# A change to a kernel

A Trainium2 kernel in raw Bass. Each change is traced through the code before it is run; then its result is given, and at the end why.

## The inputs

From the reference program:

~~~python
D_MODEL = 1024
BATCH = 1
SEQ = 256
DEPTH = 2
HEAD_DIM = 64
MIX_WIDTH = D_MODEL
N_HEADS_A = (MIX_WIDTH // 2) // (2 * HEAD_DIM)
DV_A = 2 * HEAD_DIM
N_HEADS_B = (MIX_WIDTH // 2) // HEAD_DIM
DILATED_PATTERNS = ((128, 1), (512, 4), (2048, 16))
N_HEADS_C = (MIX_WIDTH // 2) // HEAD_DIM
MOBA_BLOCK = 256
MOBA_TOPK = 3
MOBA_Q_CHUNK = 16
N_HEADS_D = (MIX_WIDTH // 2) // HEAD_DIM
FORGET_BIAS_INIT = 4.0
Q_BLOCK = 128
NUM_BUCKETS = 32
MAX_DISTANCE = 128
N_BIAS_HEADS = max(N_HEADS_A + N_HEADS_B, N_HEADS_C)
D_FF = -(-8 * D_MODEL // (3 * 256)) * 256
LN_EPS = 1e-5
DEEPNORM_ALPHA = (2 * DEPTH) ** 0.25
DEEPNORM_BETA = (8 * DEPTH) ** -0.25
ATTN_SCALE = HEAD_DIM ** -0.5
AB_SIZES = [N_HEADS_A * 2 * HEAD_DIM, N_HEADS_A * 2 * HEAD_DIM, N_HEADS_A * DV_A,
            N_HEADS_B * HEAD_DIM, N_HEADS_B * HEAD_DIM, N_HEADS_B * HEAD_DIM]
CD_SIZES = [N_HEADS_C * HEAD_DIM] * 3 + [N_HEADS_D * HEAD_DIM] * 3 + [N_HEADS_D]
IN_AB = sum(AB_SIZES)
def setup_inputs(seed=0):
    out = dict(first_inputs(seed))
    for name, value in second_inputs(seed + 1).items():
        if name != "x":
            out[name + "_2"] = value
    return out
def setup_inputs(seed=0):
    import zlib
    import numpy as np
    out = dict(_drawn_inputs(seed))
    spreads = {}
    factors = {'b_ada': 2.987,
     'diff_subln_g': 8.0,
     'forget_b': 24.696,
     'ssd_conv_b_2': 3.359,
     's5_a_re_2': 64.0,
     's5_b_re_2': 2.892,
     's5_b_im_2': 2.887,
     's5_c_re_2': 2.883,
     's5_c_im_2': 2.886,
     's5_b_glu_2': 8.0,
     'attn_q_norm_2': 8.0,
     'attn_k_norm_2': 8.0,
     'attn_rel_bias_2': 8.0,
     'pool_scale_2': 3.12}
    for name, (base, spread) in spreads.items():
        noise = np.random.default_rng([zlib.crc32(name.encode()), seed]).standard_normal(out[name].shape)
        drawn = base * np.exp(spread * noise) if base else spread * noise
        out[name] = jnp.asarray(drawn.astype(out[name].dtype))
    for name, factor in factors.items():
        out[name] = (out[name] * factor).astype(out[name].dtype)
    return out
~~~

## The kernel

This version passes the check below. Parts that the changes do not touch are left out, as marked.

~~~python
from contextlib import ExitStack
import numpy as np
import concourse.bass as bass
from concourse import mybir
F32 = mybir.dt.float32
F32R = mybir.dt.float32r
BF16 = mybir.dt.bfloat16
ACT = mybir.ActivationFunctionType
ALU = mybir.AluOpType
AX = mybir.AxisListType
P = 128
T = 256
TT = T // P
D = 1024
KC = D // P
# ... lines 16 to 38 left out
TR = {n: i for i, n in enumerate(["ab", "o_ab", "ff0", "cd", "o_cd", "ff1", "f1a", "even", "o_even", "f2a", "f1b",
# ... lines 40 to 42 left out
LO0 = USED0 = EVAC0 = 3
C_FF1, C_MIX, C_FF2, C_CONVB, C_CONVW, C_SSDN, C_GLUB, C_PSCALE, C_S5D, C_SUBLN, C_QN, C_KN = (
    0, 16, 32, 48, 56, 88, 92, 96, 100, 104, 105, 106)
NCOL = 107
# ... lines 47 to 61 left out
    add = np.stack([causal] * 4 + [dilated] * 8 + [causal] * 8).astype(np.float32)
# ... lines 63 to 68 left out
def build_program(nc, a, out):
    ctx = ExitStack()
    with ctx:
# ... lines 72 to 75 left out
        bank = [ctx.enter_context(nc.psum_tensor(f"bank{i}", [P, 512], F32)) for i in range(8)]
# ... lines 77 to 80 left out
        t32 = sb("t32", [P, KC, T])
        hH = sb("hH", [P, KC, T], F32R)
        hL = sb("hL", [P, KC, T], F32R)
        mix = sb("mix", [P, 10368])
# ... lines 85 to 87 left out
        ident = sb("ident", [P, P])
        ones = sb("ones", [P, P])
        zeros = sb("zeros", [P, 640], BF16)
        cols = sb("cols", [P, NCOL])
        colC = sb("colC", [P, 48])
        adaC = sb("adaC", [P, 2, 32])
        lower = sb("lower", [P, P])
        upper = sb("upper", [P, P])
        silc = sb("silc", [P, KC])
# ... lines 97 to 103 left out
        rowR = sb("rowR", [P, T])
# ... lines 105 to 113 left out
        qT = carve(mix, 0, KC, T)
        kT = carve(mix, 2048, KC, T)
        v = carve(mix, 4096, TT, D)
        bias = carve(mix, 6144, 12, T)
        sW = carve(mix, 9216, 2, 384)
        sil = carve(mix, 0, TT, UC)
        act = carve(mix, 512, TT, UC)
        tF = carve(mix, 1024, KC, T)
        ada_raw = carve(late, 0, 2, KC * 512)
# ... lines 123 to 129 stand in the diff
              "odd": (carve(late, 4096, 512), carve(late, 4608, 256))}
        late_acc = [carve(mix, at, 512) for at in (3072, 3584, 8192, 8704)]
        ada_b = carve(late, 9216, 2, 512)
        first_b = gate1[:].rearrange("p a (b c) -> p (a b) c", c=512)
        raw_full = [sem(f"raw_full{i}") for i in range(RING)]
        ada_full = [sem(f"ada_full{i}") for i in range(2)]
        hi_ready, lo_ready, unit_used = sem("hi_ready"), sem("lo_ready"), sem("unit_used")
        proj_evac = sem("proj_evac")
        ada_step = [sem(f"ada_step{i}") for i in range(2)]
        ada_mm = [sem(f"ada_mm{i}") for i in range(2)]
        ada_out = [sem(f"ada_out{i}") for i in range(2)]
        nat_ready, tr_done, t32_ready, t32_odd, th_ready, tl_ready = (
            sem(s) for s in ("nat_ready", "tr_done", "t32_ready", "t32_odd", "th_ready", "tl_ready"))
# ... lines 143 to 151 left out
        setup_in, toep_out, toep_in, out_done = (sem(s) for s in ("setup_in", "toep_out", "toep_in", "out_done"))
        events = {}
        def ev(name):
            if name not in events:
                events[name] = sem("e_" + name)
            return events[name]
# ... lines 158 to 183 left out
        def toep_tile(row, heads):
            return bass.AP(toep, row * TOEP, [[1, P], [TOEP, heads], [1, T]])
# ... lines 186 to 192 left out
        PAIR0 = {"ab": 0, "cd": 8, "odd": 16}
        def copies(name, p):
            return {"ab": p if p <= 4 else 2 * p - 4, "cd": 12 + 2 * p, "odd": 28 + 2 * p}[name]
        def shared_values(name, p):
            return name == "ab" and p < 4
# ... lines 198 to 204 stand in the diff
        SUM_BANK = {n: (4, 5, 6, 7) if n in ("o_ab", "o_cd") else (0, 1, 4, 5) if n == "o_even" else (0, 1, 2, 3) for n in SUMS}
        O_BANK = (4, 5, 0, 1)
        BUSY = {"ff0": (5, 9), "cd": (2, 5), "ff1": (5, 9), "f1a": (2, 9), "even": (0, 6)}
        BUSY_BANK = {n: 4 if n in ("ff0", "ff1") else 0 for n in TR}
# ... lines 209 to 218 left out
        ones_col = ones[:, 0:1]
# ... lines 220 to 226 left out
        lam = carve(small, 64, 8)
# ... lines 228 to 231 left out
        neg_lam = small[:, 138:139]
# ... lines 233 to 240 left out
        SET = 6144
        rows = mix[0:NCOL, SET:SET + P]
# ... lines 243 to 486 left out
        def even_act(act_e, A, step, split_py, row_copy, upper_part):
# ... lines 488 to 490 left out
            def first_tap(k):
                act_e.wait_ge(proj_evac, u0 + k + 1 + EVAC0)
                for c in (2 * k, 2 * k + 1):
                    last = A(xbcT[:, c, :], xpad[:, c, 0:T], ACT.Identity, scale=cols[:, C_CONVW + c:C_CONVW + c + 1],
                             bias=cols[:, C_CONVB + c:C_CONVB + c + 1])
# ... lines 496 to 592 left out
        def even_dve(dve, step, split_py, lower_part):
            TTn, TS, STT = dve.tensor_tensor, dve.tensor_scalar, dve.scalar_tensor_tensor
# ... lines 595 to 843 left out
        def odd_act(act_e, A, step, split_py, row_copy, pair_probs, pair_copy, pair_out, pair_direct):
# ... lines 845 to 878 left out
            for g, c in enumerate((2, 3, 6, 7)):
                last = A(t32[:, c, :], bank[6 + g // 2][:, (g % 2) * T:(g % 2) * T + T], ACT.Copy,
                         scale=cols[:, C_PSCALE + g:C_PSCALE + g + 1])
# ... lines 882 to 905 left out
        def odd_dve(dve, step, split_py, pair_maxima, pair_normalise, lower_parked, lower_direct):
            TTn, TS = dve.tensor_tensor, dve.tensor_scalar
# ... lines 908 to 992 left out
        def _(sp):
            def unit(slot, n, src):
                sp.wait_ge(lo_ready, n + (LO0 - RING + 1))
                dst, half = raw[:, slot, :].rearrange("p (k c) -> p k c", k=src.shape[1]), src.shape[1] // 2
                for k in (0, half):
                    sp.dma_start(dst[:, k:k + half, :], src[:, k:k + half, :]).then_inc(raw_full[slot], 16)
# ... lines 999 to 1006 left out
            def straight(name, units, first=0):
                for u, src in enumerate(units[first:], first):
                    n = START[name] + u
                    unit(n % RING, n, src)
            def ffn(name):
                wg, g0, wu, u0, wd = ffn_w[name]
                n0 = START[name]
                def gate_up(slot, n, half, c0):
                    sp.wait_ge(lo_ready, n + (LO0 - RING + 1))
                    dst = raw[:, slot, :].rearrange("p (k c) -> p k c", c=2 * UC)
                    for at, w, first in ((0, wg, g0), (UC, wu, u0)):
                        src = w[D // 2 * half:D // 2 * half + D // 2, bass.ds(c0 + first, UC)].rearrange("(k p) c -> p k c", p=P)
                        sp.dma_start(dst[:, :, at:at + UC], src).then_inc(raw_full[slot], 16)
                gate_up(n0 % RING, n0, 0, 0)
                gate_up((n0 + 1) % RING, n0 + 1, 1, 0)
                with sp.Fori(1, FC - 1) as i:
                    n = i * 3 + (n0 - 1)
                    gate_up((n0 + 2) % RING, n, 0, i * UC)
                    gate_up((n0 + 3) % RING, n + 1, 1, i * UC)
                    unit((n0 + 4) % RING, n + 2, row_unit(wd, i * UC - UC))
                gate_up((n0 + 29) % RING, n0 + 29, 0, FF - UC)
# ... lines 1028 to 1053 stand in the diff
            straight("o_cd", [row_unit(o_w["o_cd"], UC * u) for u in range(4)])
            ffn("ff1")
            ffn("f1a")
            straight("even", [col_unit(a["even_w_in_2"][0], c) for c in EVEN_COLS])
            straight("o_even", [row_unit(o_w["o_even"], UC * u) for u in range(4)])
            ffn("f2a")
            ffn("f1b")
            straight("odd", [col_unit(a["odd_w_in_2"][0], c) for c in ODD_COLS])
            straight("o_odd", [row_unit(o_w["o_odd"], UC * u) for u in (2, 3, 0, 1)])
            ffn("f2b")
            for n, (tt, h) in enumerate(((0, 0), (0, 1), (1, 0), (1, 1))):
                c = slice(512 * h, 512 * h + 512)
                sp.wait_ge(ev("x_final"), n + 1)
                sp.dma_start(out[0][P * tt:P * tt + P, c], x[:, tt, c]).then_inc(out_done, 16)
            sp.wait_ge(out_done, 64)
        @block.gpsimd
        def _(pool):
# ... lines 1071 to 1073 left out
            def ada(l, slot, c0, used):
                pool.wait_ge(ada_step[slot], used)
                pool.dma_start(ada_b[0:1, slot, :], a["b_ada"][l:l + 1, bass.ds(c0, 512)]).then_inc(ada_full[slot], 16)
                pool.dma_start(ada_raw[:, slot, :].rearrange("p (k c) -> p k c", k=KC),
                               a["w_ada"][l][:, bass.ds(c0, 512)].rearrange("(k p) c -> p k c", p=P))\
                    .then_inc(ada_full[slot], 16)
            def late_halves(l, c0, used):
                rows = ada_raw[:, 1, :].rearrange("p (k c) -> p k c", k=KC)
                src = a["w_ada"][l][:, bass.ds(c0, 512)].rearrange("(k p) c -> p k c", p=P)
                pool.wait_ge(ada_step[1], used + 44)
                pool.dma_start(ada_b[0:1, 1, :], a["b_ada"][l:l + 1, bass.ds(c0, 512)]).then_inc(ada_full[1], 16)
                pool.dma_start(rows[:, 0:KC // 2, :], src[:, 0:KC // 2, :]).then_inc(ada_full[1], 16)
                pool.wait_ge(ada_step[1], used + 48)
                pool.dma_start(rows[:, KC // 2:KC, :], src[:, KC // 2:KC, :]).then_inc(ev("late_half"), 16)
# ... lines 1088 to 1097 left out
            load(upper[:], a["k_upper"])
            pool.wait_ge(ev("toep_rows"), 2)
            pool.dma_start(toep.ap()[0:20, :], toepA).then_inc(toep_out, 16)
# ... lines 1101 to 1110 stand in the diff
            ada(0, 1, 3584, 24)
            ada(0, 0, 2560, 24)
            ada(0, 1, 4096, 32)
# ... lines 1114 to 1118 left out
            def load_ln(l, n):
                pool.dma_start(lnv[:, 0, :], a["ln_g"][l, n:n + 1, :].to_broadcast([P, D])).then_inc(ln_loaded, 16)
                pool.dma_start(lnv[:, 1, :], a["ln_b"][l, n:n + 1, :].to_broadcast([P, D])).then_inc(ln_loaded, 16)
            for l in range(2):
                pool.wait_ge(nat_ready, 2 * TR[("o_ab", "o_cd")[l]] + 2)
# ... lines 1124 to 1126 left out
                if l == 0:
                    pool.dma_start(bias[:, 0:8, :], toep_tile(12, 8)).then_inc(toep_in, 16)
# ... lines 1129 to 1238 left out
        def _(act_e):
# ... lines 1240 to 1247 left out
            def split_py(n):
                split(n % RING, n, n // RING + 1)
            def ada_evac(slot, cnt, gdst=None, cdst=None, b=None):
                act_e.wait_ge(ada_mm[slot], cnt + 2)
                if gdst is not None:
                    A(gdst, bank[b or 7][:], ACT.Copy, bias=1.0).then_inc(ada_out[slot], 1)
                else:
                    A(cdst, bank[b or (0, 3)[slot]][:, 0:4], ACT.Copy).then_inc(ada_out[slot], 1)
            def upper_part(name, g):
                if name in T32_ODD and g % 2:
                    act_e.wait_ge(t32_odd, T32_ODD[name] + g // 2 + 1)
                else:
                    act_e.wait_ge(t32_ready, T32[name] + (g // 2 if name in T32_ODD else g) + 1)
                A(hH[:, 2 * g:2 * g + 2, :], t32[:, 2 * g:2 * g + 2, :], ACT.Copy).then_inc(th_ready, 1)
# ... lines 1262 to 1290 left out
            def transposed(name, scale=None, offset=0.0, groups=4, direct=False):
                for g in range(groups):
                    if not direct:
                        if g % 2 == 0:
                            act_e.wait_ge(tr_done, TRD[name] + g + 2)
                            for c in (2 * g + 2, 2 * g + 3):
                                last = A(t32[:, c, :], bank[TURN_BANK[name][1 + g]][:, (c % 2) * T:(c % 2) * T + T], ACT.Identity,
                                         scale=scale(c), bias=offset(c) if offset else 0.0)
                            last.then_inc(t32_odd, 1)
                        upper_part(name, g)
                        continue
                    act_e.wait_ge(tr_done, TRD[name] + g + 1)
                    order = backwards if name == "o_odd" else blocks
                    for c in (2 * g, 2 * g + 1):
                        last = A(blocks(hH[:, c, :]), order(bank[TURN_BANK[name][g]][:, (c % 2) * T:(c % 2) * T + T]), ACT.Copy,
                                 scale=scale(c) if scale else 1.0)
                    last.then_inc(th_ready, 1)
            def mixer(name, o, l):
# ... lines 1309 to 1319 left out
                def upper_turned(g):
                    act_e.wait_ge(tr_done, TRD[o] + g + 1)
                    for c in (2 * g, 2 * g + 1):
                        last = A(blocks(hH[:, c, :] if g else aH[:, c, :]), backwards(bank[O_BANK[g]][:, (c % 2) * T:(c % 2) * T + T]), ACT.Copy,
                                 scale=cols[:, C_SUBLN:C_SUBLN + 1])
# ... lines 1325 to 1501 left out
            def normed_piece(name, e, tt, half):
                g = 2 * tt + half
                act_e.wait_ge(tr_done, TRD[name] + g + 1)
                for k in range(4):
                    c = 4 * half + k
                    last = A(tF[:, c, tt * P:tt * P + P], bank[TURN_BANK[name][g]][:, k * P:k * P + P], ACT.Identity,
                             scale=lnS[:, e, c:c + 1], bias=lnS[:, e, 8 + c:9 + c])
# ... lines 1509 to 1529 left out
            def rms_pieces(name, early):
                for tt in range(TT):
                    square(name, tt)
                    for half in range(2):
                        act_e.wait_ge(t32_ready, T32[name] + 2 * tt + half + 1)
                        upper_piece(tt, half)
                    split_py(early if tt == 0 else START[name] + 2)
            def square(name, tt):
                if name == "f1a":
                    act_e.wait_ge(ev("x_done"), 7 + tt)
                else:
                    act_e.wait_ge(nat_ready, 2 * TR[name] + tt + 1)
                step(A(junk, x[:, tt, :], ACT.Square, scale=1.0 / 32.0, accum_out=xss[:, tt:tt + 1]))
                A(std[:, tt:tt + 1], xss[:, tt:tt + 1], ACT.Sqrt, bias=eps_rms).then_inc(ssq_ready, 1)
            def rms_turned(name, scale, direct):
                square(name, 0)
                split_py(START[name] + 1)
                transposed(name, scale, direct=direct)
                square(name, 1)
                split_py(START[name] + 2)
            def row_copy(name):
                act_e.wait_ge(row_mm, ROW[name] + 1)
                A(rowR[:], bank[7][:, T:2 * T], ACT.Copy).then_inc(row_ready, 1)
# ... lines 1553 to 1563 stand in the diff
                            (C_GLUB, a["s5_b_glu_2"]), (C_PSCALE, a["pool_scale_2"]), (C_SUBLN, a["diff_subln_g"])):
                n = int(np.prod(src.shape)) // P
                load(rows[at:at + n, :], src.rearrange("a (k p) -> (a k) p", p=P))
            load(rows[C_S5D:C_S5D + 4, :], a["s5_d_2"][0].rearrange("(m g) i -> m (g i)", m=4))
            for at, src in ((C_QN, a["attn_q_norm_2"]), (C_KN, a["attn_k_norm_2"])):
                load(rows[at:at + 1, 0:HD], src)
                load(rows[at:at + 1, HD:P], src)
            load(rowC[0:16, :], a["s5_a_re_2"][0].rearrange("(n g) p -> n (g p)", g=2))
            load(rowC[16:32, :], a["s5_a_im_2"][0].rearrange("(n g) p -> n (g p)", g=2))
# ... lines 1573 to 1590 stand in the diff
            for l, (p, o, f) in enumerate((("ab", "o_ab", "ff0"), ("cd", "o_cd", "ff1"))):
                joined = lambda at, e: (lambda c: lnS[:, e, at + c:at + c + 1])
                if l == 1:
# ... lines 1594 to 1598 left out
                if l == 0:
                    root(1, 0)
                    root(1, 1)
                    act_e.wait_ge(ada_mm[1], 15)
                    A(adaC[:, 1, 16:32], bank[1][:, 0:16], ACT.Copy).then_inc(ada_out[1], 1)
# ... lines 1604 to 1625 left out
        def _(dve):
            step = Chain(dve, v_step)
            TTn, TS, STT = dve.tensor_tensor, dve.tensor_scalar, dve.scalar_tensor_tensor
            def split(slot, n):
# ... lines 1630 to 1632 left out
                TTn(wL[:, slot, :], raw[:, slot, :], wH[:, slot, :].bitcast(F32), ALU.subtract).then_inc(lo_ready, 1)
            def split_py(n):
                split(n % RING, n)
            def split_quarters(n):
                dve.wait_ge(hi_ready, n + 1)
# ... lines 1638 to 1659 stand in the diff
                    dve.wait_ge(ada_mm[slot], cnt + 1)
                acc = ada_acc[:, slot, :]
                for k in range(lo, hi):
                    if (slot, cnt, k) == (1, 5, 4):
                        dve.wait_ge(ev("late_half"), 16)
                    if k:
                        dve.wait_ge(ada_step[slot], cnt * 8 + k)
                    STT(acc, ada_raw[:, slot, 512 * k:512 * k + 512], silc[:, k:k + 1], ada_b[:, slot, :] if k == 0 else acc,
                        ALU.mult, ALU.add).then_inc(ada_step[slot], 1)
            def late_half(b, half, held=None):
                if half:
                    dve.wait_ge(ev("late_half"), b * 16 + 32)
                else:
                    dve.wait_ge(ada_full[1], b * 32 + 160)
                    if held is None:
                        dve.wait_ge(ada_mm[1], b + 7)
                acc = ada_acc[:, 1, :] if held is None else held
                for k in range(4 * half, 4 * half + 4):
                    if k:
                        dve.wait_ge(ada_step[1], b * 8 + (48 + k))
                    STT(acc, ada_raw[:, 1, 512 * k:512 * k + 512], silc[:, k:k + 1], ada_b[:, 1, :] if k == 0 else acc,
                        ALU.mult, ALU.add).then_inc(ada_step[1], 1)
            def lower_part(r, g):
                dve.wait_ge(th_ready, 4 * r + g + 1)
                TTn(hL[:, 2 * g:2 * g + 2, :], t32[:, 2 * g:2 * g + 2, :], hH[:, 2 * g:2 * g + 2, :].bitcast(F32),
                    ALU.subtract).then_inc(tl_ready, 1)
            def transposed(name, scale=None, offset=None, whole=True, groups=4, direct=False):
                r, base = TR[name], TRD[name]
                if direct:
                    for g in range(groups):
                        dve.wait_ge(th_ready, 4 * r + g + 1)
                        for c in (2 * g, 2 * g + 1):
                            src, upper_c = bank[TURN_BANK[name][g]][:, (c % 2) * T:(c % 2) * T + T], hH[:, c, :].bitcast(F32)
                            if scale:
                                last = STT(hL[:, c, :], src, scale(c), upper_c, ALU.mult, ALU.subtract)
                            else:
                                last = TTn(blocks(hL[:, c, :]), backwards(src), blocks(upper_c), ALU.subtract)
                        last.then_inc(tl_ready, 1)
                    return
                if whole:
                    dve.wait_ge(tr_done, base + groups)
                for g in range(groups):
                    if g % 2 and groups == 4:
                        lower_part(r, g - 1)
                        continue
                    dve.wait_ge(tr_done, base + g + 1)
                    for c in (2 * g, 2 * g + 1):
                        src, dst = bank[TURN_BANK[name][g]][:, (c % 2) * T:(c % 2) * T + T], t32[:, c, :]
                        sc = scale(c) if scale else None
                        if offset:
                            last = TS(dst, src, sc, offset(c), ALU.mult, ALU.add)
                        elif sc is not None:
                            last = TS(dst, src, sc, None, ALU.mult)
                        else:
                            last = dve.tensor_copy(dst, src)
                    last.then_inc(t32_ready, 1)
                    if g:
                        lower_part(r, g - 1)
                lower_part(r, groups - 1)
            def pair_maxima(name, p, banks):
# ... lines 1720 to 1723 left out
                for m, (_, _, _, _, b, _) in enumerate(HEADS[name][2 * p:2 * p + 2]):
# ... lines 1725 to 1728 left out
                    for tt, (lo, hi, bb) in enumerate(((0, 128, b0), (128, 384, b1))):
                        last = dve.tensor_tensor_reduce(out=sW[:, m, lo:hi], in0=bank[banks[m]][:, lo:hi], in1=bb,
                                                        scale=-1.0, scalar=3.0e38, op0=ALU.add, op1=ALU.min,
# ... lines 1732 to 1751 left out
            def mixer(name, o, l):
                n0, G0 = START[name], PAIR0[name]
                def lower_turned(g):
                    dve.wait_ge(th_ready, 4 * TR[o] + g + 1)
# ... lines 1756 to 1763 left out
                def forget(s):
                    if s == 1:
# ... lines 1766 to 1769 left out
                        STT(F8[0], F8[1], -1.0, F8[1], ALU.mult, ALU.min).then_inc(ev("fd_abs"), 1)
                        dve.memset(diag[:, 0, :], 0.0)
                        step(dve.tensor_copy(diag[:, 1, :], lower[:]))
                    elif s == 3:
                        dve.wait_ge(ev("fd_ln"), 1)
                        step(STT(F8[2], F8[1], 0.0, F8[0], ALU.max, ALU.add))
                        dve.tensor_tensor_scan(F8[3], ones[0:8, 0:1].to_broadcast([8, T]), F8[2], 0.0, ALU.mult, ALU.subtract)\
                            .then_inc(ev("fd_cum"), 1)
                    elif s == 4:
                        s5_angle()
                    elif s == 5:
                        dve.wait_ge(ev("forget_hi"), 1)
                        TTn(F8L[:, 0:128], F8[3][:, 0:128], F8H[:, 0:128].bitcast(F32), ALU.subtract)
                        TTn(F8L[:, 128:384], F8[3], F8H[:, 128:384].bitcast(F32), ALU.subtract).then_inc(ev("forget_lo"), 1)
                split_py(n0 + 3)
# ... lines 1785 to 1790 stand in the diff
                            split_py(n0 + 4)
                    else:
                        pair_normalise(name, p)
                    if l == 0 and s == 10:
                        sq = qT[:, 0:4, :].rearrange("p (a k) t -> p a (k t)", a=TT)
# ... lines 1796 to 1820 left out
                if l == 1:
                    for g in range(2):
                        lower_parked(4 * TR[o] + g, 2 * g, 2, 2 * g).then_inc(tl_ready, 1)
# ... lines 1824 to 1974 left out
            def lower_piece(name, tt, half):
                c, t = slice(4 * half, 4 * half + 4), slice(tt * P, tt * P + P)
                dve.wait_ge(th_ready, 4 * TR[name] + 2 * tt + half + 1)
                TTn(hL[:, c, t], tF[:, c, t], hH[:, c, t].bitcast(F32), ALU.subtract).then_inc(tl_ready, 1)
            def rms_piece(name, tt, half, gain):
                g, c, t = 2 * tt + half, slice(4 * half, 4 * half + 4), slice(tt * P, tt * P + P)
                dve.wait_ge(tr_done, TRD[name] + g + 1)
                by = cols[:, gain + 4 * half:gain + 4 * half + 4].unsqueeze(2).to_broadcast([P, 4, P])
                TTn(tF[:, c, t], bank[TURN_BANK[name][g]][:].rearrange("p (k t) -> p k t", k=4), by, ALU.mult).then_inc(t32_ready, 1)
            def rms_pieces(y, name, gain):
                residual_half(y, 0, 0)
                residual_half(y, 0, 1).then_inc(nat_ready, 1)
# ... lines 1987 to 1990 left out
                residual_half(y, 1, 1).then_inc(nat_ready, 1)
# ... lines 1992 to 2000 left out
            def row_scale(name, tt):
                dve.wait_ge(ssq_ready, 2 * RMS[name] + tt + 1)
                last = dve.reciprocal(rstd[:, tt:tt + 1], std[:, tt:tt + 1])
                if name in ROW:
                    step(last)
                    last = TS(diag[:, tt, :], ident[:], rstd[:, tt:tt + 1], None, ALU.mult)
                last.then_inc(diag_ready, 1)
            def rms_turned(name, scale, direct):
                transposed(name, scale, direct=direct, whole=False)
                split_py(START[name] + 1)
# ... lines 2011 to 2029 stand in the diff
            step(dve.memset(toepE[:, 383:384], 0.0))
            dve.tensor_copy(toepE[:, 128:383], relrow[:, 255:0:-1]).then_inc(ev("toep_rows"), 1)
            dve.tensor_tensor_reduce(out=lamrow[:, 0:64], in0=lamrow[:, 0:64], in1=lamrow[:, 64:128], scale=1.0,
# ... lines 2033 to 2045 stand in the diff
            dve.wait_ge(ev("cols_tr"), 1)
            dve.tensor_copy(lnC[:], bank[2][:, 176:240])
            dve.tensor_copy(colC[:], bank[2][:, 128:176]).then_inc(ev("cols_ready"), 1)
# ... lines 2049 to 2064 stand in the diff
            def s5_angle():
                dve.wait_ge(ev("s5_dt"), 1)
                step(TTn(th, dt, ai, ALU.mult))
                step(TS(t10, th, 1.0 / (2.0 * np.pi), ROUND_MAGIC, ALU.mult, ALU.add))
                step(TS(t10, t10, ROUND_MAGIC, None, ALU.subtract))
                step(STT(r, t10, -TWO_PI_PARTS[0], th, ALU.mult, ALU.add))
                step(STT(r, t10, -TWO_PI_PARTS[1], r, ALU.mult, ALU.add))
                step(STT(r, t10, -TWO_PI_PARTS[2], r, ALU.mult, ALU.add))
                step(TS(r, r, 3.1415925, -3.1415925, ALU.min, ALU.max))
                step(TTn(th, dt, ar, ALU.mult))
                dve.sem_inc(ev("s5_angle"), 1)
# ... lines 2076 to 2154 left out
        def _(pe):
# ... lines 2156 to 2185 left out
            def part(slot, n, dst, tokens, lo, hi, name=None):
                if lo == 0:
                    pe.wait_ge(lo_ready, n + (LO0 + 1))
                H, L = (w[:, slot, :].rearrange("p (k c) -> p k c", k=KC) for w in (wH, wL))
                for half, k in (by_pairs() if name else by_halves())[lo:hi]:
                    at, out_c = slice(half * P, half * P + P), slice(half * T, half * T + T)
                    if name and half == 0 and k % 2 == 0:
                        pe.wait_ge(tl_ready, 4 * TR[name] + k // 2 + 1)
                    if tokens:
                        pairs = ((hH[:, k, at], H[:, k, :]), (hH[:, k, at], L[:, k, :]), (hL[:, k, at], H[:, k, :]))
                    else:
                        pairs = ((H[:, k, at], hH[:, k, :]), (H[:, k, at], hL[:, k, :]), (L[:, k, at], hH[:, k, :]))
                    for i, (w, z) in enumerate(pairs):
                        last = mm(dst[:, out_c], w, z, start=opens(name, half, k, i), stop=(k == KC - 1 and i == 2), skip_group_check=True)
                if hi == 2 * KC:
                    last.then_inc(unit_used, 1)
# ... lines 2202 to 2228 left out
            def ada(l, slot, cnt, gate, b=None):
                pe.wait_ge(ada_step[slot], cnt * 8 + 8)
                pe.wait_ge(ada_out[slot], cnt + 1)
                acc = ada_acc[:, slot, :]
                if gate:
                    mm(bank[b or 7][:], ones[:], acc, start=True, stop=True).then_inc(ada_mm[slot], 1)
                else:
                    b = bank[b or (0 if slot == 0 else 3)]
                    for u in range(4):
                        last = mm(b[:, u:u + 1], acc[:, u * P:u * P + P], ones_col, start=True, stop=True)
                    last.then_inc(ada_mm[slot], 1)
            def keep_busy(b, count):
                for _ in range(count):
                    mm(bank[b][:], zeros[:, 0:128], zeros[:, 128:640], start=True, stop=True, skip_group_check=True)
# ... lines 2243 to 2257 left out
            def transposed(name):
                busy = BUSY[name] if name in BUSY else (0, 0)
                if name in ("ab", "cd"):
                    keep_busy(TURN_BANK[name][0], busy[0])
                    turn_tile(name, 0)
                if name == "cd":
                    held_columns()
                turn_tile(name, 1)
                keep_busy(BUSY_BANK[name], busy[1])
                if name == "cd":
                    pe.wait_ge(ada_out[1], 12)
# ... lines 2269 to 2332 left out
            def mixer(name, o, l):
                n0, u0, G0 = START[name], PROJ[name], PAIR0[name]
                def dense(lo, hi):
                    for u in range(12):
                        first, end = max(lo - 16 * u, 0), min(hi - 16 * u, 16)
                        if first >= end:
                            continue
                        if first == 0:
                            pe.wait_ge(proj_evac, u0 + u + EVAC0 - 2)
                        part((n0 + u) % RING, n0 + u, bank[4 + u % 3], u % 3 == 2, first, end, None if u else name)
                def evacuated(u):
                    pe.wait_ge(proj_evac, u0 + u + 1 + EVAC0)
# ... lines 2345 to 2356 left out
                def turn_o(g):
# ... lines 2358 to 2362 left out
                    last.then_inc(tr_done, 1)
                def out_half(u, tt, sides=(0, 1)):
                    n = n0 + 12 + u
                    if tt == 0:
                        pe.wait_ge(tl_ready, 4 * TR[o] + u + 1)
                        pe.wait_ge(lo_ready, n + (LO0 + 1))
                    high, low = (aH, aL) if l == 0 and u == 0 else (hH, hL)
                    if (l, u, tt) == (0, 0, 0):
                        rows_half(n % RING, high, low, 0, 0, True, False, o, (0,))
                        pe.wait_ge(tl_ready, 4 * TR[o] + 2)
                        sides = (1,)
                    last = rows_half(n % RING, high, low, 2 * u, tt, u == 0, u == 3, o, sides)
                    if tt == 1 and sides[-1] == 1:
# ... lines 2376 to 2387 stand in the diff
                        if p >= 1:
                            turn(p - 1)
                        scores(p)
                    elif p >= 1:
# ... lines 2392 to 2399 left out
                    if l == 0 and s in (6, 8, 11):
                        pe.wait_ge(ada_out[0 if s == 8 else 1], 5 if s == 11 else 4)
# ... lines 2402 to 2405 left out
                if l == 0:
                    pe.wait_ge(ada_out[0], 5)
                evacuated(11)
                out_half(0, 1)
                if l == 0:
                    ada_turn(*ADA_TURN[l][13], 2)
                    pe.wait_ge(ada_out[1], 6)
# ... lines 2413 to 2426 left out
            def ffn(name, after=None, with_ada=False):
# ... lines 2428 to 2557 left out
                rows_half(a_slot, aH, aL, 0, 1, False, False, None, (1,)).then_inc(unit_used, 1)
# ... lines 2559 to 2563 left out
                rows_half(b_slot, hH, hL, 0, 1, False, True, None, (1,)).then_inc(unit_used, 1)
# ... lines 2565 to 2572 left out
            def drive_weights(r):
# ... lines 2574 to 2578 left out
                for i in range(4):
                    f = 4 * r + i
                    last = pe.transpose(bank[7][:, i * P:i * P + P], SD[:, f // 16, f % 16, :], ident[:])
                last.then_inc(ev("sd_tr"), 1)
            def ada_late(b):
                pe.wait_ge(ada_step[1], b * 8 + 56)
                pe.wait_ge(ada_out[1], b + 7)
# ... lines 2586 to 2613 stand in the diff
                mixer(p, o, l)
                ffn(f, with_ada=(l == 0))
            for l, (f1, p, o, f2) in enumerate((("f1a", "even", "o_even", "f2a"), ("f1b", "odd", "o_odd", "f2b"))):
                ffn(f1, p)
                transposed(p)
                if l == 0:
                    even_pe(pe, mm, cols_unit, part, rows_half, rows_last, narrow, row_bc, keep_busy, turn_tile)
# ... lines 2621 to 2638 left out
~~~

## The check

Each version is built for the chip and then run in the instruction-level simulator with its race detector on. The run must end, and the outputs must be finite and agree with the reference within bounds. A version can fail by a data race, a semaphore race, a deadlock, NaN or inf, wrong values, a read of memory that it has not written, or a refusal by the build. The simulator fills memory that was never written with NaN and refuses most reads of bytes that still belong to an earlier tile. The race detector takes semaphore waits and drains, with what follows from them, as order. Queue order serves between TensorE's matmuls and transposes, except in the row-tile case below; on another engine it does not order a compute instruction's write after an earlier compute instruction's read, whatever the distance. It also counts as data races, when nothing orders them, two engines on one PSUM bank and 32-partition quadrant, reads included; two matmuls from different row tiles of one tiling mode into one bank and quadrant; and two Pool instructions in which different Q7 cores both read or both write the same 16 partitions, the cores being counted from each operand's start partition. A wait on an engine's compute instruction covers its earlier compute instructions. Most reads of SBUF or PSUM bytes last written under another tensor's name are refused, padding included.

## Change 1, to the kernel above

~~~diff
--- before.py
+++ after.py
@@ -123,7 +123,9 @@
         ada_acc = carve(late, 8192, 2, 512)
         first_raw = [[z.rearrange("p (k c) -> p k c", c=512) for z in halves] for halves in
                      ((ada_raw[:, 0, 0:2048], ada_raw[:, 0, 2048:4096]), (ada_raw[:, 1, 0:2048], ada_raw[:, 1, 2048:4096]),
-                      (mix[:, 0:2048], mix[:, 2048:4096]), (t32[:].rearrange("p k t -> p (k t)"), mix[:, 4096:6144]))]
+                      (mix[:, 0:2048], mix[:, 2048:4096]), (ada_raw[:, 0, 0:2048], ada_raw[:, 0, 2048:4096]))]
+        FIRST = (2, 0, 3, 1)
+        silz = rowR[:].rearrange("p (k m) -> p k m", m=32)
         lnv = carve(mix, 4096, 2, D)
         gate1 = sb("gate1", [P, 2, D])
         pW = {"ab": (gate1[:, 1, 0:512], gate1[:, 1, 512:768]), "cd": (carve(late, 4096, 512), carve(late, 4608, 256)),
@@ -198,7 +200,7 @@
         LEAD, STEPS = 36, 13
         PARKED = {"ab": {4: 2}, "cd": {p: p for p in range(5)}, "odd": {0: 0}}
         TURN_BANK = {n: (0, 1, 2, 3) if n in ("ff0", "ff1") else (2, 3, 6, 7) if n == "f2a" else (4, 6, 5, 7) if n in FFN
-                     else (4, 5, 6, 7) for n in TR}
+                     else (4, 5, 1, 7) if n == "ab" else (4, 5, 6, 7) for n in TR}
         GU_BANK, ACT_BANK = (4, 5), 6
         def gu_bank(name, i, tt):
             return 7 if name == "f1a" and isinstance(i, int) and (i, tt) == (1, 0) else GU_BANK[tt]
@@ -1028,26 +1030,23 @@
                 gate_up((n0 + 30) % RING, n0 + 30, 1, FF - UC)
                 unit((n0 + 31) % RING, n0 + 31, row_unit(wd, FF - 2 * UC))
                 unit((n0 + 32) % RING, n0 + 32, row_unit(wd, FF - UC))
-            def first_ada(b):
+            def first_piece(i):
                 for half in range(2):
-                    k, at = (2 if (b, half) == (0, 0) else 0), KC // 2 * half
-                    src = a["w_ada"][0][P * (at + k):P * at + D // 2, 512 * b:512 * b + 512]
-                    sp.dma_start(first_raw[b][half][:, k:KC // 2, :], src.rearrange("(k p) c -> p k c", p=P))\
-                        .then_inc(ev(f"ada_in{b}{half}"), 16)
-            def first_quarter():
-                src = a["w_ada"][0][0:2 * P, 0:512]
-                sp.dma_start(first_raw[0][0][:, 0:2, :], src.rearrange("(k p) c -> p k c", p=P)).then_inc(ev("ada_quarter"), 16)
+                    rows, c0 = D // 2 * half, 512 * FIRST[i]
+                    src = a["w_ada"][0][rows:rows + D // 2, c0:c0 + 512]
+                    sp.dma_start(first_raw[i][half], src.rearrange("(k p) c -> p k c", p=P)).then_inc(ev(f"ada_in{i % 3}{half}"), 16)
             sp.dma_start(rows_c, a["c"].rearrange("o (k p) -> (o k) p", p=P)).then_inc(ev("first_in"), 16)
             sp.dma_start(ident[:], a["k_ident"]).then_inc(ev("first_in"), 16)
-            first_quarter()
-            first_ada(0)
-            first_ada(1)
-            first_ada(2)
-            first_ada(3)
+            first_piece(0)
+            sp.dma_start(x[:], a["x"][0].rearrange("(a p) d -> p a d", p=P)).then_inc(ev("x_in"), 16)
             ab_units = [col_unit(a["w_in_ab"][0], 1536 * (u // 6) + 256 * (u // 3 % 2) + 512 * (u % 3)) for u in range(12)]
             straight("ab", ab_units[0:1])
-            sp.dma_start(x[:], a["x"][0].rearrange("(a p) d -> p a d", p=P)).then_inc(ev("x_in"), 16)
-            straight("ab", ab_units, 1)
+            first_piece(1)
+            straight("ab", ab_units[0:2], 1)
+            first_piece(2)
+            sp.wait_ge(ev("first_sum"), 1)
+            first_piece(3)
+            straight("ab", ab_units, 2)
             straight("o_ab", [row_unit(o_w["o_ab"], UC * u) for u in range(4)])
             ffn("ff0")
             qkv("cd", a["w_in_cd"][0])
@@ -1101,10 +1100,10 @@
             pool.dma_start(toep.ap()[20:28, :], toepE).then_inc(toep_out, 16)
             pool.wait_ge(toep_out, 32)
             pool.wait_ge(ev("cols_tr"), 1)
-            pool.wait_ge(ev("x_in"), 16)
-            pool.dma_start(bias[:, 0:12, :], toep_tile(0, 12)).then_inc(toep_in, 16)
-            pool.wait_ge(ada_step[1], 16)
             pool.wait_ge(raw_full[2], 32)
+            pool.dma_start(bias[:, 0:4, :], toep_tile(0, 4)).then_inc(toep_in, 16)
+            pool.dma_start(bias[:, 4:12, :], toep_tile(4, 8)).then_inc(ev("toep_more"), 16)
+            pool.wait_ge(ev("first_sum"), 4)
             ada(0, 1, 3072, 16)
             pool.wait_ge(unit_used, USED0 + 3)
             ada(0, 0, 2048, 16)
@@ -1553,11 +1552,13 @@
             def load(dst, src):
                 act_e.dma_start(dst, src).then_inc(ev("rows_in"), 16)
             act_e.wait_ge(ev("first_b_zero"), 1)
-            act_e.dma_start(first_b[0:1, 0, :], a["b_ada"][0:1, 0:512]).then_inc(ev("first_b0"), 16)
+            act_e.dma_start(first_b[0:1, 0, :], a["b_ada"][0:1, 0:512]).then_inc(ev("first_b"), 16)
             act_e.wait_ge(ev("first_b_zero"), 2)
             act_e.dma_start(first_b[0:1, 1:4, :].rearrange("p a c -> p (a c)"), a["b_ada"][0:1, 512:2048]).then_inc(ev("first_b"), 16)
             step(A(small[:, 139:140], eps_ln, ACT.Silu))
             act_e.wait_ge(ev("c_cols"), 1)
+            act_e.wait_ge(ev("consts"), 1)
+            A(silz[:, :, 0], bank[0][:, 0:8], ACT.Silu).then_inc(ev("silc"), 1)
             A(silc[:], bank[0][:, 0:8], ACT.Silu).then_inc(ev("silc"), 1)
             for at, src in ((C_FF1, a["ffn1_norm_2"]), (C_MIX, a["mix_norm_2"]), (C_FF2, a["ffn2_norm_2"]),
                             (C_CONVB, a["ssd_conv_b_2"]), (C_CONVW, a["ssd_conv_w_2"][0]), (C_SSDN, a["ssd_norm_2"]),
@@ -1573,18 +1574,30 @@
             load(rowL[0:32, :], a["ln_g"].rearrange("l n (k p) -> (l n k) p", p=P))
             load(rowL[32:64, :], a["ln_b"].rearrange("l n (k p) -> (l n k) p", p=P))
             load(dt2, a["s5_log_dt_2"][0].rearrange("(n g) -> n g", g=2))
-            def first_ada(b):
-                ada_evac(b % 2, b // 2, cdst=adaC[:, 0, 4 * b:4 * b + 4])
-            first_ada(0)
+            def first_out(i):
+                b = FIRST[i]
+                act_e.wait_ge(ev("first_cols"), i + 1)
+                A(adaC[:, 0, 4 * b:4 * b + 4], bank[0][:, 16 + 4 * i:20 + 4 * i], ACT.Copy, bias=1.0 if b >= 2 else 0.0)\
+                    .then_inc(ev("first_out"), 1)
+            def first_turned(h):
+                act_e.wait_ge(ev("first_out"), 2 * h + 2)
+                act_e.wait_ge(tr_done, 2 * h + 2)
+                for c in (4 * h + 2, 4 * h + 3):
+                    last = A(t32[:, c, :], bank[TURN_BANK["ab"][2 * h + 1]][:, (c % 2) * T:(c % 2) * T + T], ACT.Identity,
+                             scale=adaC[:, 0, 8 + c:9 + c], bias=adaC[:, 0, c:c + 1])
+                last.then_inc(t32_odd, 1)
+                upper_part("ab", 2 * h)
+                upper_part("ab", 2 * h + 1)
+            first_out(0)
+            split_py(0)
+            first_out(1)
+            first_turned(0)
+            split_py(1)
             act_e.wait_ge(ev("lam_part"), 1)
             A(lam[0:1, 2:4], lam[0:1, 0:2], ACT.Exp).then_inc(ev("lam_part"), 1)
-            first_ada(1)
-            first_ada(2)
-            split_py(0)
-            first_ada(3)
-            act_e.wait_ge(ev("scale_ready"), 1)
-            transposed("ab", lambda c: adaC[:, 0, 8 + c:9 + c], lambda c: adaC[:, 0, c:c + 1])
-            split_py(1)
+            first_out(2)
+            first_out(3)
+            first_turned(1)
             split_py(2)
             act_e.wait_ge(ev("cols_ready"), 2)
             e = 0
@@ -1638,22 +1651,15 @@
                 for half, done in enumerate((ev("lo_half"), lo_ready)):
                     at = slice(UNIT // 2 * half, UNIT // 2 * half + UNIT // 2)
                     TTn(wL[:, n % RING, at], raw[:, n % RING, at], wH[:, n % RING, at].bitcast(F32), ALU.subtract).then_inc(done, 1)
-            def ada(slot, cnt, first=None):
-                if first is None:
-                    dve.wait_ge(ada_full[slot], cnt * 32 - 32)
+            def ada(slot, cnt):
+                dve.wait_ge(ada_full[slot], cnt * 32 - 32)
                 dve.wait_ge(ada_mm[slot], cnt + 1)
                 acc = ada_acc[:, slot, :]
-                rows_b = ada_b[:, slot, :] if first is None else first_b[:, first, :]
                 for k in range(KC):
-                    if (first, k) == (0, 0):
-                        dve.wait_ge(ev("ada_quarter"), 16)
-                    elif first is not None and (first, k) in ((0, 2), (0, 4), (1, 0), (1, 4), (2, 0), (2, 4), (3, 0), (3, 4)):
-                        dve.wait_ge(ev(f"ada_in{first}{2 * k // KC}"), 16)
-                    src = ada_raw[:, slot, 512 * k:512 * k + 512] if first is None else first_raw[first][2 * k // KC][:, k % (KC // 2), :]
                     if k:
                         dve.wait_ge(ada_step[slot], cnt * 8 + k)
-                    STT(acc, src, silc[:, k:k + 1], rows_b if k == 0 else acc, ALU.mult, ALU.add)\
-                        .then_inc(ada_step[slot], 1)
+                    STT(acc, ada_raw[:, slot, 512 * k:512 * k + 512], silc[:, k:k + 1], ada_b[:, slot, :] if k == 0 else acc,
+                        ALU.mult, ALU.add).then_inc(ada_step[slot], 1)
             def ada_some(slot, cnt, lo, hi):
                 if lo == 0:
                     dve.wait_ge(ada_full[slot], cnt * 32 - 32)
@@ -1785,6 +1791,8 @@
                 dve.wait_ge(toep_in, (16, 32)[l])
                 for s in range(STEPS):
                     p = s // 2
+                    if (l, s) == (0, 8):
+                        dve.wait_ge(ev("toep_more"), 16)
                     if s % 2 == 0:
                         pair_maxima(name, p, (0, 1))
                         if s == 0:
@@ -2011,19 +2019,33 @@
                 row_scale(name, 0)
                 row_scale(name, 1)
                 split_py(START[name] + 2)
-            for s, k in ((lo_ready, LO0), (unit_used, USED0), (proj_evac, EVAC0), (nat_ready, 2), (ada_mm[0], 1),
-                         (ada_mm[1], 1), (ada_out[0], 1), (ada_out[1], 1)):
+            for s, k in ((lo_ready, LO0), (unit_used, USED0), (proj_evac, EVAC0), (nat_ready, 2), (ada_mm[0], 3),
+                         (ada_mm[1], 3), (ada_out[0], 3), (ada_out[1], 3), (ada_step[0], 16), (ada_step[1], 16)):
                 dve.sem_inc(s, k)
+            dve.memset(rowR[:], 0.0).then_inc(ev("consts"), 1)
+            dve.memset(zeros[:], 0.0).then_inc(ev("consts"), 1)
             dve.memset(first_b[:, 0, :], 0.0)
             dve.memset(eps_ln, LN_EPS).then_inc(ev("first_b_zero"), 1)
             dve.memset(first_b[:, 1:4, :], 0.0).then_inc(ev("first_b_zero"), 1)
             dve.memset(ones[:], 1.0)
             dve.memset(eps_rms, RMS_EPS)
-            dve.memset(zeros[:], 0.0).then_inc(ev("consts"), 1)
-            dve.memset(ada_b[:], 0.0)
-            dve.wait_ge(ev("silc"), 1)
-            dve.wait_ge(ev("first_b0"), 16)
-            ada(0, 0, 0)
+            dve.memset(ada_b[:], 0.0).then_inc(ev("consts"), 1)
+            def first_acc(i):
+                dve.wait_ge(ev("first_sum"), i + 1)
+                if i >= 2:
+                    dve.wait_ge(ev("first_cols"), i - 1)
+                TTn(ada_acc[:, i % 2, :], bank[3][:], first_b[:, FIRST[i], :], ALU.add).then_inc(ev("first_acc"), 1)
+            def first_turned(h):
+                dve.wait_ge(ev("first_out"), 2 * h + 2)
+                dve.wait_ge(tr_done, 2 * h + 1)
+                for c in (4 * h, 4 * h + 1):
+                    last = TS(t32[:, c, :], bank[TURN_BANK["ab"][2 * h]][:, (c % 2) * T:(c % 2) * T + T], adaC[:, 0, 8 + c:9 + c],
+                              adaC[:, 0, c:c + 1], ALU.mult, ALU.add)
+                last.then_inc(t32_ready, 1)
+                lower_part(TR["ab"], 2 * h)
+                lower_part(TR["ab"], 2 * h + 1)
+            dve.wait_ge(ev("first_b"), 32)
+            first_acc(0)
             dve.wait_ge(ev("toep_mm"), 1)
             TTn(toepA, bank[1][0:20, 0:TOEP], addc, ALU.add).then_inc(ev("toep_rows"), 1)
             dve.tensor_copy(toepE[:, 0:128], relrow[:, 256:257].to_broadcast([8, 128]))
@@ -2033,13 +2055,14 @@
                                      scalar=0.0, op0=ALU.mult, op1=ALU.add, accum_out=lam[0:1, 0:1])
             dve.tensor_tensor_reduce(out=lamrow[:, 128:192], in0=lamrow[:, 128:192], in1=lamrow[:, 192:256], scale=1.0,
                                      scalar=0.0, op0=ALU.mult, op1=ALU.add, accum_out=lam[0:1, 1:2]).then_inc(ev("lam_part"), 1)
-            dve.wait_ge(ev("first_b"), 16)
-            ada(1, 0, 1)
+            split_py(0)
+            first_acc(1)
+            first_turned(0)
             dve.wait_ge(setup_in, 16 * SETUP_LOADS)
             dve.wait_ge(ev("rows_in"), 16 * ROW_LOADS)
             dve.tensor_copy(rowC[32:48, :].rearrange("n (g p) -> n g p", g=2), dt2.unsqueeze(2).to_broadcast([16, 2, HD]))\
                 .then_inc(ev("dt_rows"), 1)
-            ada(0, 1, 2)
+            split_py(1)
             dve.wait_ge(ev("lam_part"), 2)
             step(TTn(lam[0:1, 4:5], lam[0:1, 3:4], lam[0:1, 2:3], ALU.subtract))
             TS(lam[0:1, 5:6], lam[0:1, 4:5], -LAMBDA_INIT, None, ALU.add).then_inc(ev("lam_part"), 1)
@@ -2049,16 +2072,11 @@
             step(dve.tensor_copy(cols[:], bank[2][:, 0:NCOL]))
             TS(cols[:, C_SUBLN:C_SUBLN + 1], cols[:, C_SUBLN:C_SUBLN + 1], 1.0 - LAMBDA_INIT, None, ALU.mult)
             TS(cols[:, C_QN:C_QN + 1], cols[:, C_QN:C_QN + 1], ATTN_SCALE, None, ALU.mult).then_inc(ev("cols_ready"), 1)
-            ada(1, 1, 3)
-            split_py(0)
-            dve.wait_ge(ada_out[0], 3)
-            dve.wait_ge(ada_out[1], 3)
-            step(TS(adaC[:, 0, 8:16], adaC[:, 0, 8:16], 1.0, None, ALU.add))
-            dve.sem_inc(ev("scale_ready"), 1)
-            transposed("ab", lambda c: adaC[:, 0, 8 + c:9 + c], lambda c: adaC[:, 0, c:c + 1], whole=False)
+            first_acc(2)
+            first_acc(3)
+            first_turned(1)
             dve.wait_ge(ev("lam_part"), 4)
-            dve.tensor_copy(neg_lam, bank[1][:, 384:385])
-            split_py(1)
+            dve.tensor_copy(neg_lam, bank[0][:, 400:401])
             split_py(2)
             ar, ai = colC[:, 0:16], colC[:, 16:32]
             co, si, fr, fi, mag, t5, dt, th, r, sh, t10, t11 = (s5c[:, n, :] for n in range(12))
@@ -2376,12 +2394,17 @@
                         last.then_inc(unit_used, 1)
                 def ada_turn(slot, cnt, b):
                     ada(l, slot, cnt, slot == 0, b)
-                dense(0, 16)
+                if l == 0:
+                    first_half(0, 8)
+                    first_half(1, 8)
+                    dense(32, LEAD)
+                else:
+                    dense(0, 16)
                 if l == 1:
                     pe.wait_ge(t32_ready, T32["cd"] + 2)
                     pe.wait_ge(t32_odd, T32_ODD["cd"] + 2)
                     narrow(0).then_inc(ev("fd_mm"), 1)
-                dense(16, LEAD)
+                    dense(16, LEAD)
                 for s in range(STEPS):
                     p = s // 2
                     if s % 2 == 0:
@@ -2586,28 +2609,65 @@
                 for u in range(4):
                     last = mm(bank[7][:, u:u + 1], ada_acc[:, 1, u * P:u * P + P], ones_col, start=True, stop=True)
                 last.then_inc(ada_mm[1], 1)
+            def first_half(u, lo):
+                part(u, u, bank[4 + u], False, lo, lo + 8, "ab")
+            def first_sums(i, busy):
+                for half in range(2):
+                    pe.wait_ge(ev(f"ada_in{i % 3}{half}"), 16 * (i // 3 + 1))
+                    if i and half == 0:
+                        pe.wait_ge(ev("first_acc"), i)
+                    for j in range(4):
+                        last = mm(bank[3][32 * j:32 * j + 32, :], silz[:, 4 * half + j, :], first_raw[i][half][:, j, :],
+                                  start=(half == 0), stop=(half == 1), skip_group_check=True)
+                    keep_busy(6, busy[half])
+                last.then_inc(ev("first_sum"), 1)
+            def first_cols(i):
+                pe.wait_ge(ev("first_acc"), i + 1)
+                for u in range(4):
+                    last = mm(bank[0][:, 16 + 4 * i + u:17 + 4 * i + u], ada_acc[:, i % 2, u * P:u * P + P], ones_col,
+                              start=True, stop=True)
+                last.then_inc(ev("first_cols"), 1)
             pe.wait_ge(ev("first_in"), 32)
             pe.transpose(bank[0][:, 0:8], rows_c, ident[0:8, 0:8]).then_inc(ev("c_cols"), 1)
-            pe.wait_ge(ev("consts"), 1)
+            pe.wait_ge(ev("consts"), 2)
+            keep_busy(6, 4)
+            pe.wait_ge(ev("silc"), 1)
+            first_sums(0, (4, 0))
+            pe.wait_ge(ev("consts"), 3)
             pe.wait_ge(ev("table_in"), 16 * 6)
             mm(bank[1][0:20, 0:TOEP], table, onehot, start=True, stop=True).then_inc(ev("toep_mm"), 1)
-            ada(0, 0, 0, False)
-            ada(0, 1, 0, False)
+            pe.wait_ge(ev("silc"), 2)
+            first_cols(0)
+            pe.wait_ge(ev("toep_rows"), 1)
+            pe.wait_ge(ev("x_in"), 16)
+            for tt in range(TT):
+                for k in range(KC):
+                    at = (k % 2) * T + tt * P
+                    last = pe.transpose(bank[TURN_BANK["ab"][k // 2]][:, at:at + P], x[:, tt, k * P:k * P + P], ident[:])
+                    if tt and k % 2:
+                        last.then_inc(tr_done, 1)
+            keep_busy(6, 12)
+            first_sums(1, (8, 0))
+            keep_busy(6, 3)
+            first_cols(1)
+            keep_busy(6, 10)
+            first_half(0, 0)
+            first_half(1, 0)
             pe.wait_ge(ev("rows_in"), 16 * ROW_LOADS)
             pe.wait_ge(ev("dt_rows"), 1)
             pe.transpose(bank[2][:, 0:NCOL], rows, ident[0:NCOL, 0:NCOL])
             pe.transpose(bank[2][:, 176:240], rowL, ident[0:64, 0:64])
             pe.transpose(bank[2][:, 128:176], rowC, ident[0:48, 0:48]).then_inc(ev("cols_tr"), 1)
-            ada(0, 0, 1, False)
-            pe.wait_ge(ev("toep_rows"), 1)
-            keep_busy(1, 16)
-            ada(0, 1, 1, False)
-            pe.wait_ge(ev("x_in"), 16)
-            transposed("ab")
+            first_sums(2, (0, 0))
+            keep_busy(6, 3)
+            first_cols(2)
             pe.wait_ge(ev("lam_part"), 3)
-            mm(bank[1][:, 384:385], ones[0:1, :], lam[0:1, 5:6], start=True, stop=True).then_inc(ev("lam_part"), 1)
-            pe.wait_ge(ada_out[0], 3)
-            keep_busy(0, 4)
+            mm(bank[0][:, 400:401], ones[0:1, :], lam[0:1, 5:6], start=True, stop=True).then_inc(ev("lam_part"), 1)
+            keep_busy(6, 6)
+            first_sums(3, (8, 0))
+            keep_busy(6, 3)
+            first_cols(3)
+            keep_busy(6, 10)
             for l, (p, o, f) in enumerate((("ab", "o_ab", "ff0"), ("cd", "o_cd", "ff1"))):
                 if l == 1:
                     transposed(p)
~~~

### Trace

1. The hunks in order.
 - Piece 3 of `first_raw` moves from `t32`/`mix` to `ada_raw[:, 0, ...]`. `FIRST = (2, 0, 3, 1)` and `silz`, a view of `rowR`, are new.
 - `TURN_BANK["ab"]` becomes (4, 5, 1, 7).
 - SP: pieces are loaded in `FIRST` order, piece 3 waits on `first_sum` >= 1, and `x` and units 0 and 1 move earlier.
 - Pool: the `bias` load is split into `toep_in` and `toep_more`; `ada(0, 1, 3072, 16)` follows `first_sum` >= 4.
 - ACT: `silz`, `first_out`, `first_turned`, and the order of the splits.
 - DVE: `ada` loses `first`; preset counts rise; `first_acc` and `first_turned` are added; `neg_lam` now reads bank 0.
 - PE: `first_sums` goes into bank 3 in four column tiles, `first_cols` into bank 0, turns come early, `first_half` is split, and `keep_busy` uses bank 6.

2. Preset counts. The old code ran four pieces, two per slot, 8 steps each, so `ada_step` reached 16 per slot. The new presets are `ada_step` 16 and `ada_mm`, `ada_out` 3 (1 + 2). `ada(0, 1, 3072, 16)` still passes at 16. The counts agree. Since `ada_step` is preset early, Pool's first reload of `ada_raw` slot 1 is held by `first_sum` >= 4 instead. `ada(0,0,2048,16)` follows on the same queue.

3. `silz`: [P, 256] viewed as [P, 8, 32]. `silz[:, :, 0]` gets silu in column 0, the others are zero from `dve.memset(rowR[:], 0.0)`, the first `consts` increment. ACT waits `consts` >= 1. PE waits `silc` >= 1. The stationary operand is [128, 32] and the moving operand [128, 512], so the output is 32 partitions. Row 32j of bank 3 holds the sum for k = j and k = 4 + j; the other rows are zero. Is rowR plain fp32 like the moving `ada_raw`? `sb("rowR", [P, T])` has no dtype, as `t32` has none, and `t32` holds fp32. The pair matches.

4. PSUM groups. For each half, j selects quadrant j. With half 0 `start=True`, the zero region is the bank on that quadrant only, as the Trainium skill states on its PSUM page; half 1 accumulates there. The j tiles differ in column tile, not row tile, because K is 128. The writes are legal at partitions 0, 32, 64 and 96.

5. `first_acc`: bank 3 plus `first_b[:, FIRST[i], :]`. Row 0 of `first_b` has the bias, other rows zero from the memsets. `first_cols` multiplies by `ones_col`, summing all 128 partitions: four live rows plus the bias once. That is the right total. `dve.wait_ge(ev("first_b"), 32)`: two DMAs at 16 each, both required. The two halves of `first_b` rows are zeroed before the loads by `first_b_zero` 1 and 2. The values close.
 DVE `first_acc(i)` for i >= 2 waits `first_cols` >= i - 1, so `ada_acc` slot i % 2 has been read. PE waits `first_acc` >= i before overwriting bank 3. Both orders close.

6. Raw piece slots. i = 0 uses `ada_raw` 0, i = 1 `ada_raw` 1, i = 2 `mix[0:4096]`, i = 3 `ada_raw` 0 after `first_sum` >= 1, whose matmul waited `ada_in00` and `ada_in01` at 16. `ada_in0*` reaches 16 then 32 with the second issue ordered after the wait of the first. `first_sums(3)` waits 16 * 2 = 32. No intermediate count can be mistaken. `mix[0:4096]` is `qT` and `kT`: who writes it later? Projection evacuations need units complete, and unit completion is on PE after `first_sums(2)`. PE order supplies it, through `unit_used`.

7. `bias` is `mix[6144:9216]` and `rows` sits at `SET` = 6144 too. Rows are read by the transposes that increment `cols_tr`; Pool still waits `cols_tr`. The dropped waits were `x_in` and `ada_step[1]` 16. Does `bias` overlap anything `x_in` guarded? `x` is its own buffer; the wait appears to pace the DMA. `toepA` is covered by `toep_out` 32. `cols_tr` is awaited by Pool before the load, so the earlier `dt_rows` write is covered as well. Heads 0 to 3 are used up to p = 3 with `toep_in` 16; HEADS for "ab" pairs 0 to 3 use A heads (4 heads, two maps each), and p = 4 starts at s = 8, where `toep_more` is awaited. Does `toep_in` still count (16, 32)? One 16 for l = 0, then the second load adds 16. It agrees.

8. Bank 0 sharing. PE: transposed `c` into columns 0:8, ACT reads columns 0:8 twice for `silz` and `silc`. `first_cols(0)` waits `silc` >= 2 before writing bank 0, so no collision. `first_cols(i)` writes bank 0 while ACT reads columns of piece i - 1 in `first_out`. Does anything order PE's `first_cols(1)` after `first_out(0)`? PE's `first_cols(1)` waits `first_acc` >= 2. On DVE, `first_acc(1)` follows `split_py(0)`, which waits `hi_ready` for unit 0. ACT's `split_py(0)` comes after `first_out(0)`, and the wait on an engine's compute instruction covers its earlier compute ones. That closes piece 1.
 For `first_cols(2)`: DVE `first_acc(2)` follows DVE `first_turned(0)`, which waits `first_out` >= 2. Closed. For `first_cols(3)`: does DVE wait `first_out` >= 3 before `first_acc(3)`? The lines between are `first_acc(2)` and `first_acc(3)`; the latter waits `first_sum` >= 4 and `first_cols` >= 2 only. PE before `first_cols(3)` has waits `lam_part` >= 3, `ada_in0*` >= 32 and `first_acc` 3 and 4. `first_out(2)` on ACT waits `first_cols` >= 3 and reads bank 0 columns 24:28.

9. Is there another path? The `lam_part` matmul writes bank 0 column 400 after `first_cols(2)` on PE, with only `lam_part` >= 3. That third count comes from DVE's `TS(lam[0:1, 5:6], ...)`, which follows `lam_part` >= 2 from ACT's Exp. On ACT, Exp precedes `first_out(2)`. So nothing in `lam_part` covers `first_out(2)`. Thus ACT's `first_out(2)` read of bank 0, all partitions, and PE's write at column 400 of bank 0 have no order: both follow `first_cols(2)` and neither waits for the other. Can ACT's earlier Exp wait count as cover? It comes before the read, so no. `lam_part` 4 is the matmul's own increment, awaited by DVE, not ACT.

10. Could the same-bank rule excuse it? The skill's PSUM page says a collision is by bank and quadrant, with disjoint columns colliding too, and the check counts the same. Column 400 is written with M = 128 partitions, so all four quadrants meet. `keep_busy(6, 3)` lies before `first_cols(2)`, not after, and busy work is not order. DVE's `neg_lam` read of bank 0 also follows only `lam_part` 4, and `first_turned(1)` before it waits `first_out` >= 4, so that one is covered.

11. Remaining places. TURN_BANK "ab" bank 1: `toepA` read of bank 1 is ordered by `toep_rows` >= 1 before the turns. `first_half(0, 0)` into bank 4 waits `tl_ready` 1 and 2, which follow DVE's bank 4 read and, through `th_ready`, ACT's bank 5 read. Bank 5 closes likewise. `first_half(., 8)` needs `tl_ready` 3 and 4, given by `first_turned(1)`. Unit 2's `dense(32, LEAD)` goes to bank 6, used only by `keep_busy` on PE. No wait cycle appears: ACT and DVE need only PE steps issued before their blockers.

12. Weighing. Deadlock, counts and values close in the printed lines. The open pair is `first_out(2)` reading bank 0 against the column-400 matmul, and then `first_cols(3)`, for which the later waits, on `ada_in0*` and `first_acc`, come without `first_out` 3. The missing order holds on every schedule that the detector examines. The forecast is a data race on PSUM bank 0.

Verdict before the run: it fails with a data race (chance of passing: 10 in 100).

### Result

The version failed with a data race.

~~~text
PsumBankConflict: PSUM bank conflict (core 0): Activation READ(bank0) and the earlier PE WRITE(bank0) both use PSUM bank 0, partitions 0-31, and nothing orders them: the earlier instruction is PE instruction #150 and engine Activation is only synchronized with PE instructions through #149.
Prior Instruction I-4995 :  PE Matmult wait:S[e_lam_part]>=3 out=[dt.float32@bank0_set+400:[[512, 128], [1, 1]]] in=[dt.float32@s_small_set+69:[[512, 1], [1, 1]], dt.float32@s_ones_set:[[128, 1], [1, 128]]] start_tensor_calc=True stop_tensor_calc=True tile_size=(32, 128) tile_position=(0, 0)  update:S[e_lam_part]++1
Current Instruction I-1277 : ACT Activation wait:S[e_first_cols]>=3 out=[dt.float32@s_adaC_set+12:[[64, 128], [1, 4]]] in=[dt.float32@bank0_set+24:[[512, 128], [1, 4]], 1, 1, 0] func=ActivationFunctionType.Copy  update:S[e_first_out]++1
~~~

## Trying a fix

Steps 8 to 10 found it. I-4995 is the column-400 matmul on `lam_part` >= 3; I-1277 is `first_out(2)`, reading columns 24:28. PE needs `first_out` >= 3 before that matmul; there, one wait also orders `first_cols(3)`.

~~~diff
--- before.py
+++ after.py
@@ -2663,4 +2663,5 @@
             first_cols(2)
             pe.wait_ge(ev("lam_part"), 3)
+            pe.wait_ge(ev("first_out"), 3)
             mm(bank[0][:, 400:401], ones[0:1, :], lam[0:1, 5:6], start=True, stop=True).then_inc(ev("lam_part"), 1)
             keep_busy(6, 6)
~~~

`first_out` reaches 3 only when ACT has read columns 24:28, so both later PE writes to bank 0 follow that read. `first_out(2)` needs `first_cols` 3, already issued, and nothing from the blocked matmul, so no cycle forms. `first_out(3)` waits for `first_cols` 4, behind the matmul; DVE reads column 400 after `first_out` 4. The remaining risk is a fault in left-out lines, hidden until now. Chance of passing: 83 in 100.

The patched version passed the check.

The run confirms that this one `pe.wait_ge(ev("first_out"), 3)` orders both later setup writes to bank 0 after ACT's read, with no wait cycle and no further fault; the patched version was not run on a chip. It cures the fault and keeps the change. It gives up an overlap: `keep_busy(6, 6)` and `first_sums(3, (8, 0))` now also queue behind that read, though they use banks 6 and 3.

## Why change 1 failed

The rule comes from the check and from the Trainium skill's PSUM page: two engines on one bank and 32-partition quadrant need an order, disjoint columns included. The old kernel wrote this product to column 384 of bank 1, while ACT's `first_ada` read banks 0 and 3.

A chip could be harmed: that page measured TensorE writes against ScalarE reads raising `PSUM_COLLISION`, with mostly wrong data read. This kernel on a chip is not run.

The trace in hindsight. The forecast was right, by the real cause. Steps 9 and 10 decided it.

Step 8's close for piece 1 rests on `split_py`'s partly left-out body, and step 7's on the unprinted `HEADS`. Steps 8 and 12 left a second pair open, `first_cols(3)` against `first_out(2)`. The failing run stopped earlier and does not show it, but its lines had no order, and the `first_out` wait of the patched version closes it by PE's queue. The passing run raises no objection to the counts, banks and slots of steps 2 to 7 and 11.

To carry over. When a change puts several small results into one PSUM bank, check for each TensorE write that every other engine's access to the same bank and 32-partition quadrants is ordered against it: either the write's own waits or earlier ones in PE's queue cover the access, with what follows from them, or the access waits for the write. Disjoint columns do not help and a semaphore raised before the read does not cover it.
